# A change to a kernel

A Trainium2 kernel in Tile for eight cores. Each change is traced through the code before it is run; then its result is given, and at the end why.

## The inputs

From the reference program:

~~~python
D_MODEL = 1024
BATCH = 1
SEQ = 256
DEPTH = 2
CHUNK = 64
PLE_DIM = 256
N_MIXERS = 2
N_LAYERS_A = (DEPTH + 1) // 2
N_LAYERS_B = DEPTH // 2
EPS = 1e-6
GMLP_BLOCK = 128
GMLP_DIM = 2 * D_MODEL
GMLP_GROUPS = 8
GMLP_GROUP_DIM = GMLP_DIM // GMLP_GROUPS
MLSTM_INNER = 2 * D_MODEL
MLSTM_HEADS = 8
MLSTM_HEAD_DIM = MLSTM_INNER // MLSTM_HEADS
MLSTM_CONV = 4
QKV_BLOCK = 4
QKV_NBLK = MLSTM_INNER // QKV_BLOCK
D_FF = 2816
N_EXPERTS = 8
TOP_K = 2
kernel_name = 'hybrid_gmlp_mlstm_moe_streaming'
~~~

The reference program's inputs, by name, type and shape, before any split over the cores:

~~~text
x: bfloat16 [1, 256, 1024]
p: bfloat16 [2, 1, 256, 256]
norm_mix: bfloat16 [2, 1024]
norm_ffn: bfloat16 [2, 1024]
norm_ple: bfloat16 [2, 1024]
norm_final: bfloat16 [1024]
ga_w_in: bfloat16 [1, 1024, 4096]
ga_ln_g: bfloat16 [1, 2048]
ga_ln_b: bfloat16 [1, 2048]
ga_w_s: bfloat16 [1, 8, 128, 128]
ga_b_s: bfloat16 [1, 8, 128]
ga_w_out: bfloat16 [1, 2048, 1024]
mb_w_in: bfloat16 [1, 1024, 4096]
mb_conv_w: bfloat16 [1, 4, 2048]
mb_conv_b: bfloat16 [1, 2048]
mb_wq: bfloat16 [1, 512, 4, 4]
mb_wk: bfloat16 [1, 512, 4, 4]
mb_wv: bfloat16 [1, 512, 4, 4]
mb_w_gate: bfloat16 [1, 6144, 16]
mb_b_gate: bfloat16 [1, 16]
mb_norm_g: bfloat16 [1, 2048]
mb_skip: bfloat16 [1, 2048]
mb_w_out: bfloat16 [1, 2048, 1024]
fd_w_gate: bfloat16 [1, 1024, 2816]
fd_w_up: bfloat16 [1, 1024, 2816]
fd_w_down: bfloat16 [1, 2816, 1024]
fe_router: bfloat16 [1, 1024, 8]
fe_w_gate: bfloat16 [1, 8, 1024, 2816]
fe_w_up: bfloat16 [1, 8, 1024, 2816]
fe_w_down: bfloat16 [1, 8, 2816, 1024]
ple_w_proj: bfloat16 [2, 256, 1024]
ple_w_gate: bfloat16 [2, 1024, 1024]
~~~

## The kernel

This version passes the check below. Parts that the changes do not touch are left out, as marked.

~~~python
import concourse.bass as bass
from concourse import mybir
C8 = ("core_a", "core_b", "hbm")
GROUPS = [list(range(8))]
BF = mybir.dt.bfloat16
F32 = mybir.dt.float32
I32 = mybir.dt.int32
ALU = mybir.AluOpType
ACT = mybir.ActivationFunctionType
AX = mybir.AxisListType
EPS = 1e-6
CAP = 128
CAP1 = 100
PBYTES = 46 * 1024
REGIONS = {
    "a": "x_tok h_tok x_oc vg uT ctb vh gT gt1 lbf bsf onf rsw lbr bsr ws wT aT sg0 sg1 vst vsr t1_0 t1_1",
    "b": "zc zt sxT xcT qT kT va xmT gpart grecv zer tri Mr W PT hn oT o1 gs sgx",
    "c": "x5g e5 embg x6g th6 s6 hs y esg0 esg1 eat0 eat1 xgf htb hb hrt sel selw swT rtf x5t x6 iota lgr ext osel osw oyb oat osg oswT",
}
def input_shard_spec():
    return {
        "norm_ffn": (None, C8),
# ... lines 23 to 47 left out
def kernel(tc, ins, outs):
    nc = tc.nc
    V, A, P, T, S = nc.vector, nc.scalar, nc.gpsimd, nc.tensor, nc.sync
    out = outs[0]
    from contextlib import ExitStack
    with ExitStack() as st:
# ... lines 54 to 57 left out
        def ps(shape, dt=F32):
            return pp.tile(shape, dt, name="ps", tag="ps")
        slots, cursor = {}, {"p": 0, "a": 0, "b": 0, "c": 0}
        region = {n: r for r, names in REGIONS.items() for n in names.split()}
        def sbt(shape, dt, name, tag=None):
            size = 2 if dt == BF else 4
            for d in shape[1:]:
                size *= d
            size = (size + 31) // 32 * 32
            key = tag or name
            if key not in slots:
                r = region.get(key, "p")
                slots[key] = (cursor[r] + (0 if r == "p" else PBYTES), size)
                cursor[r] += size
                assert r != "p" or cursor[r] <= PBYTES, cursor
            off, cap = slots[key]
            assert size <= cap, name
            return sb.tile(shape, dt, name=name, offset=off)
        def wtile(shape, off, name):
            return wp.tile(shape, BF, name=name, offset=off)
        pend = []
        def load(o, i):
            d = S.dma_start(out=o, in_=i)
            for g in pend:
                tc.add_manual_dep(
                    d.ins, g.ins.name,
                    mybir.DependencyInfo(mybir.DependencyClass.Sync, mybir.DependencyReason.DATA), reason="pace")
            return d
        def gate(inst):
            pend.clear()
            pend.append(inst)
# ... lines 89 to 118 left out
        def preload(func):
            A.activation(out=warm[:], in_=epst[:], func=func)
        def busy_pe(n):
            wps = ps([128, 512])
            for _ in range(n):
                T.matmul(wps[:], lhsT=ones[:], rhs=wsrc[:], start=True, stop=True)
        preload(ACT.Sqrt)
        busy_pe(5)
        ws = sbt([128, 128], BF, "ws")
        P.dma_start(out=ws[:], in_=ins["ga_w_s"][0, 0])
# ... lines 129 to 162 left out
        def load_fd():
            load(fdg[:], ins["fd_w_gate"][0].rearrange("(c p) f -> p c f", p=128))
            load(fdu[:], ins["fd_w_up"][0].rearrange("(c p) f -> p c f", p=128))
        def load_fdd():
            load(fdd[:, 0:2, :], ins["fd_w_down"][0, 0:256, :].rearrange("(c p) f -> p c f", p=128))
        pw, pj = [], []
        p_tok = sbt([128, 2, 2, 256], BF, "p_tok")
        def load_ple(l):
            off = (41984, 47104)[l]
            pw.append(wtile([128, 8, 128], off, f"pw{l}"))
            pj.append(wtile([128, 2, 128], off + 2048, f"pj{l}"))
            if l == 0:
                load(p_tok[:], ins["p"].rearrange("l o (b t) f -> t (l o b) f", b=2).rearrange("t (l b) f -> t l b f", l=2))
            load(pj[l][:], ins["ple_w_proj"][l].rearrange("(c p) f -> p c f", p=128))
            load(pw[l][:], ins["ple_w_gate"][l].rearrange("(c p) f -> p c f", p=128))
# ... lines 178 to 180 left out
        def load_mlstm():
            wgv = ins["mb_w_gate"][0].rearrange("(k r) g -> k r g", k=3)
            for k in range(3):
                load(wgt[:, k], wgv[k, bass.ds(pid * 256, 256), :].rearrange("(c p) g -> p c g", p=128))
            mv = ins["mb_w_in"][0].rearrange("(c p) f -> p c f", p=128)
            for xz in range(2):
                load(min_[:, :, xz, :], mv[:, :, bass.ds(pid * 256 + xz * 2048, 256)])
            load(mout[:], ins["mb_w_out"][0].rearrange("(c p) f -> p c f", p=128))
        NCH, NA = 11, 7
# ... lines 190 to 213 left out
        def rsqrt(o, i, scale=1.0, bias=None):
            A.activation(out=o, in_=i, func=ACT.Sqrt, scale=scale, bias=epst[:] if bias is None else bias)
            V.reciprocal(o, o)
        na = sbt([128, 2], F32, "na")
        nb = sbt([128, 2], F32, "nb")
        def newton_rsqrt(y, v):
            V.tensor_scalar(out=y.bitcast(I32), in0=v.bitcast(I32), scalar1=-0.5, scalar2=1597463007.0, op0=ALU.mult, op1=ALU.add)
            for src, dst, c in ((y, nb[:], -3.0), (nb[:], y, -12.0)):
                for b in range(2):
                    V.scalar_tensor_tensor(out=na[:, b:b + 1], in0=src[:, b:b + 1], scalar=src[:, b:b + 1], in1=v[:, b:b + 1],
                                           op0=ALU.mult, op1=ALU.mult)
                V.scalar_tensor_tensor(out=dst, in0=na[:], scalar=c, in1=src, op0=ALU.add, op1=ALU.mult)
        HB = [slice(0, 128), slice(128, 256)]
        class Norm:
            def __init__(self, gcol, name, smul=1.0, early=None, busy=2):
                self.gcol, self.smul, self.early, self.busy = gcol, smul, early, busy
                self.xg = sbt([128, 256], BF, "xg")
                self.sq = sbt([128, 256], BF, "sq")
                self.sp = sbt([128, 2], F32, "sp")
                self.x = sbt([128, 256], F32, name, tag="x" + str(int(name[1]) % 2))
                self.hr = sbt([128, 8, 256], BF, "hr", tag="hT2" if int(name[1]) % 2 else "hT")
                self.sr = sbt([128, 8, 2], F32, "sr")
                self.outs = [self.hr, self.sr]
                self.nsem = 3
            def half(self, cc, sems, b, xr):
                h = HB[b]
                V.tensor_scalar(out=self.xg[:, h], in0=xr[b][:], scalar1=self.gcol, scalar2=None, op0=ALU.mult)
                A.activation(out=self.sq[:, h], in_=xr[b][:], func=ACT.Square)
                cc.remote_dma_broadcast_einops(self.hr[:, :, h], self.xg[:, h], remote_sem=sems[b], repeat="R p t -> S p R t")
            def finish(self, cc, sems, xr, fill):
# ... lines 244 to 253 left out
                cc.wait_inc(sems[0], 16, acquire=[self.hr[:, :, HB[0]]])
                busy_pe(self.busy)
                if self.early:
                    self.early(self.hr)
# ... lines 258 to 260 left out
        def project(w, a, x, nxt, fill=None, fill2=None, busy=3, after=None, extra=None, begun=None):
# ... lines 262 to 264 left out
            def begin():
                for b in range(2):
                    xr.append(ps([128, 128]))
                    T.matmul(xr[b][:], lhsT=identf[:], rhs=x[:, HB[b]], start=True, stop=False)
            n = len(w)
            nm = 2 if extra is None else 4
            def products(po, q, ab, first):
                for m in range(nm):
                    for k in range(n):
                        T.matmul(po[:, m], lhsT=w[k][:, (nm * q + m) * 128:(nm * q + m + 1) * 128], rhs=ab[k],
                                 start=k == 0 and first, stop=k == n - 1 and (first or m == nm - 1))
            if extra is None:
                begin()
            with tc.collective(replica_groups=GROUPS, shared_outs=[recv[:]] + [o[:] for o in nxt.outs], sems=2 + nxt.nsem) as cc:
# ... lines 279 to 297 left out
                if extra is not None:
                    begin()
                busy_pe(busy)
                if fill:
                    fill()
# ... lines 303 to 307 left out
                for b in range(2):
# ... lines 309 to 311 left out
                    if b == 0:
                        busy_pe(1)
                return nxt.finish(cc, cc.sems[2:], xr, fill2)
        def rstd_of(sr, act=None):
            v = sbt([128, 2], F32, "rv")
            V.tensor_reduce(out=v[:], in_=sr[:].rearrange("p r b -> p b r"), axis=AX.X, op=ALU.add)
            r = sbt([128, 2], F32, "rstd")
            if act is None:
                newton_rsqrt(r[:], v[:])
            else:
                A.activation(out=r[:], in_=v[:], func=ACT.Sqrt)
                preload(act)
                V.reciprocal(r[:], r[:])
            return r
        def row_of(r, eng=None):
            r_ps = ps([128, 256])
            for b in range(2):
                T.matmul(r_ps[:, b * 128:(b + 1) * 128], lhsT=r[:, b:b + 1].broadcast_to([128, 128]), rhs=identf[:], start=True, stop=True)
            row = sbt([128, 256], F32, "row")
            if eng is None:
                A.activation(out=row[:], in_=r_ps[:], func=ACT.Copy)
            else:
                V.tensor_copy(row[:], r_ps[:])
            return row
# ... lines 336 to 354 left out
        T.transpose(w_ps[:], ws[:], ident[:])
        busy_pe(3)
        V.reciprocal(rs0[:], rs0[:])
        preload(ACT.Gelu)
# ... lines 359 to 413 left out
        for ct in range(2):
            for k in range(8):
                T.matmul(u_ps[ct][:], lhsT=gin[:, k, 0, ct * 128:(ct + 1) * 128], rhs=hT[:, k, :], start=k == 0, stop=k == 7)
        for ct in range(2):
# ... lines 418 to 420 left out
        def col(i):
            return pb[:, i:i + 1]
# ... lines 423 to 426 left out
        for b in range(2):
            T.transpose(xo_ps[:, b * 128:(b + 1) * 128], x_oc[:, b], ident[:])
        busy_pe(4)
        vh = sbt([128, 2, 256], BF, "vh")
        for b in range(2):
            V.bn_aggr(out=mv2[:, b], in_=vsr[:, :, b, :])
        V.tensor_scalar(out=vrv[:], in0=mv2[:, :, 1], scalar1=EPS, scalar2=256.0, op0=ALU.add, op1=ALU.mult)
        V.tensor_tensor(out=uT[:, 0], in0=u_ps[0][:], in1=row0[:], op=ALU.mult)
# ... lines 435 to 448 left out
        for b in range(2):
# ... lines 450 to 454 left out
            V.tensor_tensor(out=gT[:, :, HB[b]], in0=gt1[:, b], in1=uT[:, :, HB[b]], op=ALU.mult)
        busy_pe(2)
        def bdm(i, ct):
            return bd[:, i, ct].rearrange("p n j -> p (n j)")
# ... lines 459 to 461 left out
        def dg_prep():
            for j in range(4):
                for ct in range(2):
                    V.tensor_scalar(out=dg[:, j, ct], in0=ident[:], scalar1=col(CW + 2 * j + ct), scalar2=None, op0=ALU.mult)
        def gate_prep():
            for i in range(3):
                t_ps = ps([128, 2, 128], BF)
                for ct in range(2):
                    T.transpose(t_ps[:, ct], bdm(i, ct), ident[:])
                A.activation(out=bdT[:, 2 * i:2 * i + 2], in_=t_ps[:], func=ACT.Copy)
        def gate_mul():
            G_ps = ps([128, 2, 2, 16])
            for ct in range(2):
                T.matmul(G_ps[:, 0, ct], lhsT=bdT[:, 0 + ct], rhs=wgt[:, 0, ct], start=True, stop=False)
                T.matmul(G_ps[:, 0, ct], lhsT=bdT[:, 2 + ct], rhs=wgt[:, 1, ct], start=False, stop=True)
                T.matmul(G_ps[:, 1, ct], lhsT=bdT[:, 4 + ct], rhs=wgt[:, 2, ct], start=True, stop=True)
            A.activation(out=Gw[:], in_=G_ps[:], func=ACT.Copy)
# ... lines 479 to 482 left out
        FT = [(0, 128), (128, 128), (256, 96)]
        gps = {}
        ple_ps = [[], []]
        def ple_mm(l, hr, b):
            g_ps = ps([128, 128])
            ple_ps[l].append(g_ps)
            for k in range(8):
                T.matmul(g_ps[:], lhsT=hr[:, k, HB[b]], rhs=pw[l][:, k], start=k == 0, stop=k == 7)
        def ffn_early(hr):
            for i in range(2):
                gps[i, 0] = ps([128, 256])
                for k in range(8):
                    T.matmul(gps[i, 0][:, HB[0]], lhsT=(fdg, fdu)[i][:, k, 0:128], rhs=hr[:, k, HB[0]], start=k == 0, stop=k == 7)
# ... lines 496 to 498 left out
        gate(w)
        P.tensor_scalar(out=hng[:], in0=pb[:, NG:NG + 2], scalar1=0.5, scalar2=None, op0=ALU.mult)
        P.tensor_scalar(out=hsk[:], in0=pb[:, SK:SK + 2], scalar1=0.5, scalar2=None, op0=ALU.mult)
        P.memset(xmT[:, :, 0:4], 0.0)
        P.memset(va[:, :, 256:257], 1.0)
        load_ple(0)
        load_fdd()
        load_mlstm()
        hr, sr, x1 = n1.hr, n1.sr, n1.x
        FT = [(0, 128), (128, 128), (256, 96)]
        aT = sbt([128, 3, 256], BF, "aT")
        emb = []
        pT = sbt([128, 2, 2, 256], BF, "pT")
        def emb_t(l):
            for c in range(2):
                pt2 = ps([128, 2, 128], BF)
                for b in range(2):
                    T.transpose(pt2[:, b], p_tok[:, l, b, c * 128:(c + 1) * 128], ident[:])
                A.activation(out=pT[:, l, c].rearrange("p (b t) -> p b t", b=2), in_=pt2[:], func=ACT.Copy)
        def emb_e(l):
            e_ps = ps([128, 2, 128])
            for b in range(2):
                for k in range(2):
                    T.matmul(e_ps[:, b], lhsT=pT[:, l, k, b * 128:(b + 1) * 128], rhs=pj[l][:, k], start=k == 0, stop=k == 1)
            e = sbt([128, 2, 128], F32, f"emb{l}")
            A.activation(out=e[:], in_=e_ps[:], func=ACT.Copy, scale=0.5)
            emb.append(e)
        def ffn_mm(i, m, h):
            f0, fn = FT[m]
            if (i, m) not in gps:
                gps[i, m] = ps([128, 256])
            for k in range(8):
                T.matmul(gps[i, m][0:fn, h], lhsT=(fdg, fdu)[i][:, k, f0:f0 + fn], rhs=hr[:, k, h], start=k == 0, stop=k == 7)
        sgs = {}
        def ffn_gate(m):
            fn = FT[m][1]
            t1 = sbt([128, 256], F32, f"t1_{m}", tag=("t1_0", "t1_1", "gt1")[m])
            V.tensor_tensor(out=t1[0:fn], in0=gps[0, m][0:fn], in1=row[0:fn], op=ALU.mult)
            sg = sgs[m] = sbt([128, 256], F32, f"sg{m}", tag=("sg0", "sg1", "vg")[m])
            A.activation(out=sg[0:fn], in_=t1[0:fn], func=ACT.Silu)
        def ffn_rows(m):
            fn = FT[m][1]
            V.tensor_tensor(out=sgs[m][0:fn], in0=sgs[m][0:fn], in1=row[0:fn], op=ALU.mult)
        def ffn_out(m, h=slice(0, 256)):
            fn = FT[m][1]
            V.tensor_tensor(out=aT[0:fn, m, h], in0=sgs[m][0:fn, h], in1=gps[1, m][0:fn, h], op=ALU.mult)
        ffn_mm(0, 0, HB[1])
        row = row_of(rstd_of(sr, ACT.Silu))
        ffn_mm(1, 0, HB[1])
        ALLT = slice(0, 256)
        ffn_mm(0, 1, ALLT)
        ffn_mm(0, 2, ALLT)
        ffn_mm(1, 1, ALLT)
        ffn_mm(1, 2, ALLT)
        ffn_gate(0)
        ffn_gate(1)
        ffn_rows(0)
        ffn_out(0)
        ffn_rows(1)
        ffn_gate(2)
        ffn_rows(2)
        ffn_out(1)
        for b in range(2):
            ffn_out(2, HB[b])
        emb_t(0)
        n2 = Norm(col(NP), "x2", 1024.0, early=lambda hr: ple_mm(0, hr, 0))
        w = project([fdd[0:fn, m] for m, (f0, fn) in enumerate(FT)],
                    lambda b: [aT[0:fn, m, HB[b]] for m, (f0, fn) in enumerate(FT)], x1, n2, lambda: (emb_e(0), gate_prep(), dg_prep()), gate_mul, 1, lambda: load_piece(1))
        gate(w)
        load_piece(4)
        hr, sr, x2 = n2.hr, n2.sr, n2.x
        def ple(l, hr, sr, dt, use, e):
            ple_mm(l, hr, 1)
            g_ps = ple_ps[l]
            busy_pe(3)
            r = rstd_of(sr)
            th = sbt([128, 2, 128], F32, "th")
            t2 = sbt([128, 2, 128], dt, f"t2_{l}")
            for b in range(2):
                A.activation(out=th[:, b], in_=g_ps[b][:], func=ACT.Tanh, scale=r[:, b:b + 1])
            if l == 0:
                preload(ACT.Sqrt)
            for b in range(2):
                V.scalar_tensor_tensor(out=t2[:, b], in0=th[:, b], scalar=1.0, in1=e[:, b], op0=ALU.add, op1=ALU.mult)
                if l:
                    use(b, th, t2[:, b])
            if l == 0:
                for b in range(2):
                    use(b, t2[:, b])
                busy_pe(4)
            return th
        m_pss = []
        def lstm_early(hr):
            for ct in range(2):
                m_pss.append(ps([128, 256]))
                m_part(hr, ct, 0)
        def m_part(hr, ct, b):
            for k in range(8):
                T.matmul(m_pss[ct][:, HB[b]], lhsT=min_[:, k, 0, ct * 128:(ct + 1) * 128], rhs=hr[:, k, HB[b]], start=k == 0, stop=k == 7)
        n3 = Norm(col(NM1), "x3", early=lstm_early)
        x_ps = [ps([128, 128]) for _ in range(2)]
        with tc.collective(replica_groups=GROUPS, shared_outs=[o[:] for o in n3.outs], sems=3) as cc:
            for b in range(2):
                T.matmul(x_ps[b][:], lhsT=identf[:], rhs=x2[:, HB[b]], start=True, stop=False)
            def use3(b, t2):
                T.matmul(x_ps[b][:], lhsT=t2, rhs=ident[:], start=False, stop=True)
                n3.half(cc, cc.sems, b, x_ps)
            ple(0, hr, sr, BF, use3, emb[0])
            w = n3.finish(cc, cc.sems, x_ps, None)
        gate(w)
        load_piece(7)
        hr, sr, x3 = n3.hr, n3.sr, n3.x
        m_part(hr, 0, 1)
        row = row_of(rstd_of(sr, ACT.Silu), V)
        m_part(hr, 1, 1)
        for ct in range(2):
            V.tensor_tensor(out=xmT[:, ct, 4:260], in0=m_pss[ct][:], in1=row[:], op=ALU.mult)
        z_pss = [ps([128, 256]) for _ in range(2)]
        def z_proj(ct, ks=range(8)):
            for k in ks:
                T.matmul(z_pss[ct][:], lhsT=min_[:, k, 1, ct * 128:(ct + 1) * 128], rhs=hr[:, k, :], start=k == 0, stop=k == 7)
        zt = sbt([128, 2, 256], F32, "zt")
        xcT = sbt([128, 2, 256], BF, "xcT")
        for ct in range(2):
            c_ps = ps([128, 256])
            for j in range(4):
                T.matmul(c_ps[:], lhsT=dg[:, j, ct], rhs=xmT[:, ct, 1 + j:257 + j], start=j == 0, stop=j == 3)
            A.activation(out=xcT[:, ct], in_=c_ps[:], func=ACT.Silu, bias=col(CB + ct))
        preload(ACT.Softplus)
        ga_ps = ps([128, 2, 16])
        for b in range(2):
            T.matmul(ga_ps[:, b], lhsT=ones[0:1, :], rhs=b8[:], start=b == 0, stop=False)
        for b in range(2):
            for ct in range(2):
                T.matmul(ga_ps[:, b], lhsT=xmT[:, ct, 4 + b * 128:4 + (b + 1) * 128], rhs=Gw[:, 1, ct], start=False, stop=False)
        zer = sbt([128, 256], F32, "zer")
        P.memset(zer[:], 0.0)
        tri = sbt([128, 128], F32, "tri")
        P.affine_select(out=tri[:], in_=onesf[:], pattern=[[1, 128]], compare_op=ALU.is_ge, fill=0.0, base=0,
                        channel_multiplier=-1)
        vv = []
        for j in range(2):
            v_ps = ps([128, 256])
            vv.append(v_ps)
            for ct in range(2):
                T.matmul(v_ps[:, ct * 128:(ct + 1) * 128], lhsT=xmT[:, ct, 4 + j * 128:4 + (j + 1) * 128], rhs=bdm(2, ct),
                         start=True, stop=True)
        for ct in range(2):
            for b in range(2):
                T.matmul(ga_ps[:, b], lhsT=xcT[:, ct, HB[b]], rhs=Gw[:, 0, ct], start=False, stop=ct == 1 and b == 1)
        gpart = sbt([128, 8, 4], F32, "gpart")
        w = V.tensor_copy(gpart[:].rearrange("p s (g b) -> p b g s", b=2), ga_ps[:].rearrange("p b (g s) -> p b g s", s=8))
        grecv = sbt([128, 8, 4], F32, "grecv")
        with tc.collective(replica_groups=GROUPS, shared_outs=[grecv[:]], sems=1) as cc:
            inc = cc.remote_dma_broadcast_einops(grecv[:], gpart[:], remote_sem=cc.sems[0], rearrange="R p S t -> S p R t")
            cc.wait_inc(cc.sems[0], inc, acquire=[grecv[:]])
        gate(w)
        load_piece(13)
        sxT = sbt([128, 2, 256], F32, "sxT")
        for ct in range(2):
            P.tensor_scalar(out=sxT[:, ct], in0=xcT[:, ct], scalar1=hsk[:, ct:ct + 1], scalar2=None, op0=ALU.mult)
        qT = sbt([128, 2, 256], BF, "qT")
        kT = sbt([128, 2, 256], BF, "kT")
        kps = []
        for ct in range(2):
            q_ps = ps([128, 2, 256])
            T.matmul(q_ps[:, 0], lhsT=bq[:, ct], rhs=xcT[:, ct], start=True, stop=True)
            T.matmul(q_ps[:, 1], lhsT=bdm(1, ct), rhs=xcT[:, ct], start=True, stop=True)
            A.activation(out=qT[:, ct], in_=q_ps[:, 0], func=ACT.Copy)
            kps.append(q_ps)
        z_proj(0)
        gsum = sbt([128, 4], F32, "gsum")
        V.tensor_reduce(out=gsum[:], in_=grecv[:].rearrange("p r t -> p t r"), axis=AX.X, op=ALU.add)
        for ct in range(2):
            V.tensor_copy(kT[:, ct], kps[ct][:, 1])
        for j in range(2):
            V.tensor_copy(va[:, j, 0:256], vv[j][:])
        fcol = sbt([128, 2], F32, "fcol")
        A.activation(out=fcol[:], in_=gsum[:, 2:4], func=ACT.Softplus, scale=-1.0)
        preload(ACT.Exp)
        zc = sbt([128, 1, 256], F32, "zc")
        A.activation(out=zc[:, 0], in_=z_pss[0][:], func=ACT.Copy)
        P.tensor_tensor(out=zt[:, 0], in0=zc[:, 0], in1=row[:], op=ALU.mult)
        ar_ps = ps([128, 256])
        for k, (h, c, m) in enumerate(((0, gsum[:, 0:1], identf), (1, gsum[:, 1:2], identf), (0, fcol[:, 0:1], tri),
                                       (1, fcol[:, 0:1], onesf), (1, fcol[:, 1:2], tri))):
            T.matmul(ar_ps[:, HB[h]], lhsT=c.broadcast_to([128, 128]), rhs=m[:], start=k == 0, stop=k == 4)
        bc_ps = ps([128, 2])
        for k, (h, m, c) in enumerate(((0, tri, fcol[:, 0:1]), (1, onesf, fcol[:, 0:1]), (1, tri, fcol[:, 1:2]))):
            T.matmul(bc_ps[:, h:h + 1], lhsT=m[:], rhs=c, start=k == 0, stop=k == 2)
        sT = [ps([128, 256]) for _ in range(2)]
        for j in range(2):
            for ct in range(2):
                T.matmul(sT[j][:, j * 128:], lhsT=kT[:, ct, j * 128:(j + 1) * 128], rhs=qT[:, ct, j * 128:], start=ct == 0, stop=ct == 1)
        z_proj(1, range(4))
        Mr = sbt([128, 256], F32, "Mr")
        V.tensor_tensor_scan(out=Mr[:], data0=ar_ps[:], data1=zer[:], initial=0.0, op0=ALU.max, op1=ALU.max)
        acol = sbt([128, 4], F32, "acol")
        bcol = sbt([128, 2], F32, "bcol")
        V.tensor_tensor(out=acol[:, 0:2], in0=bc_ps[:], in1=gsum[:, 0:2], op=ALU.add)
        V.tensor_copy(bcol[:], bc_ps[:])
        z_proj(1, range(4, 8))
        busy_pe(2)
        PT = sbt([128, 2, 256], BF, "PT")
        W = sbt([128, 2, 256], F32, "W")
        for j in range(2):
            V.tensor_tensor(out=W[:, j, j * 128:], in0=cmask[:, 0:256 - j * 128], in1=Mr[:, j * 128:], op=ALU.subtract)
            A.activation(out=W[:, j, j * 128:], in_=W[:, j, j * 128:], func=ACT.Exp, bias=acol[:, j:j + 1])
        for j in range(2):
            V.tensor_tensor(out=PT[:, j, j * 128:], in0=sT[j][:, j * 128:], in1=W[:, j, j * 128:], op=ALU.mult)
        V.tensor_tensor(out=zt[:, 1], in0=z_pss[1][:], in1=row[:], op=ALU.mult)
        mc_ps = ps([128, 2])
        for j in range(2):
            T.matmul(mc_ps[:, j:j + 1], lhsT=Mr[0:1, HB[j]], rhs=onesf[0:1, 0:1], start=True, stop=True)
        for ct in range(2):
            A.activation(out=zt[:, ct], in_=zt[:, ct], func=ACT.Tanh, scale=0.5)
        for j in range(2):
            A.activation(out=acol[:, 2 + j:3 + j], in_=mc_ps[:, j:j + 1], func=ACT.Exp, scale=-1.0, bias=bcol[:, j:j + 1])
        preload(ACT.Sqrt)
        gs = sbt([128, 2, 256], F32, "gs")
        for ct in range(2):
            P.tensor_scalar(out=gs[:, ct], in0=zt[:, ct], scalar1=hng[:, ct:ct + 1], scalar2=hng[:, ct:ct + 1], op0=ALU.mult, op1=ALU.add)
        sgx = sbt([128, 2, 256], BF, "sgx")
        def skip_term(ct):
            V.scalar_tensor_tensor(out=sgx[:, ct], in0=zt[:, ct], scalar=1.0, in1=sxT[:, ct], op0=ALU.add, op1=ALU.mult)
        skip_term(0)
        skip_term(1)
        qn_ps = ps([128, 2])
        n_ps = [ps([128, 256]) for _ in range(2)]
        for i in range(2):
            for j in range(i + 1):
                T.matmul(n_ps[i][:], lhsT=PT[:, j, HB[i]], rhs=va[:, j, 0:256], start=j == 0, stop=j == i)
            for j in range(i + 1):
                T.matmul(qn_ps[:, i:i + 1], lhsT=PT[:, j, HB[i]], rhs=va[:, j, 256:257], start=j == 0, stop=j == i)
        mpo = [ps([128, 2, 128]) for _ in range(4)]
        for q in range(4):
            for m in range(2):
                for ct in range(2):
                    T.matmul(mpo[q][:, m], lhsT=mout[:, ct, (2 * q + m) * 128:(2 * q + m + 1) * 128], rhs=sgx[:, ct, HB[0]],
                             start=ct == 0 and m == 0, stop=False)
        busy_pe(5)
        hn = sbt([128, 2, 256], BF, "hn")
        nst = sbt([128, 2, 6], F32, "nst")
        nmv = sbt([128, 2, 2], F32, "nmv")
        den = sbt([128, 2], F32, "den")
        for i in range(2):
            V.bn_stats(out=nst[:, i], in_=n_ps[i][:])
        V.scalar_tensor_tensor(out=den[:], in0=qn_ps[:], scalar=-1.0, in1=acol[:, 2:4], op0=ALU.mult, op1=ALU.max)
        V.bn_aggr(out=nmv[:, 0], in_=nst[:, 0])
        V.tensor_tensor(out=den[:], in0=den[:], in1=qn_ps[:], op=ALU.max)
        V.bn_aggr(out=nmv[:, 1], in_=nst[:, 1])
        V.scalar_tensor_tensor(out=den[:], in0=den[:], scalar=EPS, in1=den[:], op0=ALU.mult, op1=ALU.mult)
        V.tensor_tensor(out=den[:], in0=den[:], in1=nmv[:, :, 1], op=ALU.add)
        A.activation(out=den[:], in_=den[:], func=ACT.Sqrt)
        V.reciprocal(den[:], den[:])
        oT = sbt([128, 2, 256], BF, "oT")
        o1 = sbt([128, 2, 128], F32, "o1")
        nmd = sbt([128, 1], F32, "nmd")
        V.scalar_tensor_tensor(out=nmd[:], in0=nmv[:, 1, 0:1], scalar=-1.0, in1=den[:, 1:2], op0=ALU.mult, op1=ALU.mult)
        V.tensor_scalar(out=hn[:, 0], in0=n_ps[0][:], scalar1=nmv[:, 0, 0:1], scalar2=den[:, 0:1], op0=ALU.subtract, op1=ALU.mult)
        A.activation(out=hn[:, 1], in_=n_ps[1][:], func=ACT.Identity, scale=den[:, 1:2], bias=nmd[:])
        for i in range(2):
            hT_ps = ps([128, 2, 128], BF)
            for ct in range(2):
                T.transpose(hT_ps[:, ct], hn[:, i, ct * 128:(ct + 1) * 128], ident[:])
            if i == 0:
                V.tensor_tensor(out=oT[:, :, HB[i]], in0=hT_ps[:], in1=gs[:, :, HB[i]], op=ALU.mult)
            else:
                V.tensor_tensor(out=o1[:], in0=hT_ps[:], in1=gs[:, :, HB[i]], op=ALU.mult)
                V.tensor_tensor(out=oT[:, :, HB[i]], in0=o1[:], in1=sgx[:, :, HB[i]], op=ALU.add)
        triu = sbt([128, 128], BF, "triu")
        P.affine_select(out=triu[:], in_=ones[:], pattern=[[1, 128]], compare_op=ALU.is_gt, fill=0.0, base=0,
                        channel_multiplier=-1)
        ext = sbt([128, 8, 256], BF, "ext")
        P.memset(ext[:], 0.0)
        iota = sbt([128, CAP], F32, "iota")
        P.iota(iota[:], pattern=[[1, CAP]], base=0, channel_multiplier=0, allow_small_or_imprecise_dtypes=True)
        rtf = sbt([128, 8], F32, "rtf")
        P.tensor_copy(rtf[:], rtb[:])
        x4 = sbt([128, 256], F32, "x4", tag="x0")
        hrt = sbt([128, 8, 2, 128], BF, "hrt")
        lgr = sbt([128, 8, 18], F32, "lgr")
        gfb = sbt([128, 128], F32, "gfb")
        class Route:
            outs, nsem = [lgr, hrt], 3
            def __init__(self):
                self.xgf = sbt([128, 256], F32, "xgf")
                self.hb = sbt([128, 256], BF, "hb")
                self.sq = sbt([128, 256], BF, "sq")
                self.htb = sbt([128, 2, 128], BF, "htb")
                self.lgp = sbt([128, 18], F32, "lgp")
            def half(self, cc, sems, b, xr):
                h = HB[b]
                A.activation(out=self.xgf[:, h], in_=xr[b][:], func=ACT.Copy, scale=col(NF + 1))
                A.activation(out=self.sq[:, h], in_=xr[b][:], func=ACT.Square)
                V.tensor_scalar(out=self.hb[:, h], in0=xr[b][:], scalar1=col(NF + 1), scalar2=None, op0=ALU.mult)
            def finish(self, cc, sems, xr, fill):
                ht_ps = [ps([128, 128], BF) for _ in range(2)]
                lg_ps = ps([128, 9, 2])
                for b in range(2):
                    T.matmul(lg_ps[:, 0:8, b], lhsT=self.xgf[:, HB[b]], rhs=rtf[:], start=True, stop=True)
                for b in range(2):
                    T.matmul(lg_ps[:, 8:9, b], lhsT=self.sq[:, HB[b]], rhs=ones[:, 0:1], start=True, stop=True)
                w = V.tensor_copy(self.lgp[:].rearrange("p (e b) -> p e b", b=2), lg_ps[:])
                cc.remote_dma_broadcast_einops(lgr[:], self.lgp[:], remote_sem=sems[0], repeat="R p f -> S p R f")
                for b in range(2):
                    T.transpose(ht_ps[b][:], self.hb[:, HB[b]], ident[:])
                    V.tensor_copy(self.htb[:, b], ht_ps[b][:])
                cc.remote_dma_broadcast_einops(hrt[:], self.htb[:], remote_sem=sems[1], repeat="R p b f -> S p R b f")
                for b in range(2):
                    A.activation(out=x4[:, HB[b]], in_=xr[b][:], func=ACT.Copy)
                emb_t(1)
                gf_ps = ps([128, 128])
                T.matmul(gf_ps[:], lhsT=ones[0:1, :], rhs=gfr[:], start=True, stop=True)
                V.tensor_copy(gfb[:], gf_ps[:])
                busy_pe(4)
                cc.wait_inc(sems[0], 16, acquire=[lgr[:]])
                cc.wait_inc(sems[1], 16, acquire=[hrt[:]])
                return w
        w = project([mout[:, 0], mout[:, 1]], lambda b: [oT[:, ct, HB[b]] for ct in range(2)], x3, Route(),
                    after=lambda: load_piece(3), begun=mpo)
        gate(w)
        load_piece(100)
        ls = sbt([128, 9, 2], F32, "ls")
        V.tensor_reduce(out=ls[:].rearrange("p e b -> p (e b)"), in_=lgr[:].rearrange("p r f -> p f r"), axis=AX.X, op=ALU.add)
        top = sbt([128, 2, 8], F32, "top")
        r4 = sbt([128, 2], F32, "rstd")
        A.activation(out=r4[:], in_=ls[:, 8], func=ACT.Sqrt, scale=1.0 / 1024, bias=epst[:])
        preload(ACT.Silu)
        lo8 = sbt([128, 8, 2], F32, "lo8")
        V.tensor_tensor(out=lo8[:], in0=ls[:, 0:8, :], in1=oh[:].unsqueeze(2).broadcast_to([128, 8, 2]), op=ALU.mult)
        lo = sbt([128, 2], F32, "lo")
        for b in range(2):
            V.max(out=top[:, b], in_=ls[:, 0:8, b])
        V.tensor_reduce(out=lo[:], in_=lo8[:].rearrange("p e b -> p b e"), axis=AX.X, op=ALU.add)
        mkf = sbt([128, 2], F32, "mkf")
        mk = sbt([128, 2], BF, "mk")
        V.tensor_tensor(out=mk[:], in0=lo[:], in1=top[:, :, 1], op=ALU.is_ge)
        V.tensor_tensor(out=mkf[:], in0=lo[:], in1=top[:, :, 1], op=ALU.is_ge)
        mkr = sbt([128, 2], F32, "mkr")
        V.reciprocal(r4[:], r4[:])
        V.tensor_tensor(out=mkr[:], in0=mkf[:], in1=r4[:], op=ALU.mult)
        rk_ps = ps([128, 2])
        cn_ps = ps([128, 1])
        T.matmul(rk_ps[:, 0:1], lhsT=triu[:], rhs=mk[:, 0:1], start=True, stop=True)
        T.matmul(rk_ps[:, 1:2], lhsT=triu[:], rhs=mk[:, 1:2], start=True, stop=False)
        T.matmul(rk_ps[:, 1:2], lhsT=ones[:], rhs=mk[:, 0:1], start=False, stop=True)
        rk = sbt([128, 2], F32, "rk")
        for b in range(2):
            T.matmul(cn_ps[:], lhsT=ones[:], rhs=mk[:, b:b + 1], start=b == 0, stop=b == 1)
        busy_pe(2)
        V.tensor_copy(rk[:], rk_ps[:])
        cni = sbt([128, 1], I32, "cni")
        V.tensor_copy(cni[:], cn_ps[:])
        selb = sbt([128, 2, CAP], BF, "sel")
        for b in range(2):
            V.tensor_scalar(out=selb[:, b], in0=iota[:], scalar1=rk[:, b:b + 1], scalar2=mkr[:, b:b + 1], op0=ALU.is_equal, op1=ALU.mult)
        hs = sbt([128, 8, CAP], BF, "hs")
        gus = [ps([128, 4, CAP]) for _ in range(2)]
        for q in range(4):
            hs_ps = ps([128, 2, CAP])
            for c in range(2):
                for b in range(2):
                    T.matmul(hs_ps[:, c], lhsT=hrt[:, q * 2 + c, b], rhs=selb[:, b], start=b == 0, stop=b == 1)
            if q % 2:
                A.activation(out=hs[:, q * 2:q * 2 + 2], in_=hs_ps[:], func=ACT.Copy)
            else:
                V.tensor_copy(hs[:, q * 2:q * 2 + 2], hs_ps[:])
        tt = sbt([128, 2], F32, "tt")
        def combine():
            V.tensor_tensor(out=tt[:], in0=top[:, :, 0], in1=top[:, :, 1], op=ALU.add)
            V.scalar_tensor_tensor(out=tt[:], in0=lo[:], scalar=2.0, in1=tt[:], op0=ALU.mult, op1=ALU.subtract)
            V.tensor_tensor(out=tt[:], in0=tt[:], in1=r4[:], op=ALU.mult)
            A.activation(out=tt[:], in_=tt[:], func=ACT.Tanh, scale=0.5)
            V.tensor_scalar(out=tt[:], in0=tt[:], scalar1=0.5, scalar2=0.5, op0=ALU.mult, op1=ALU.add)
            V.tensor_tensor(out=tt[:], in0=tt[:], in1=mkf[:], op=ALU.mult)
        def overflow():
            combine()
            ork = sbt([128, 2], F32, "ork")
            osel = sbt([128, 2, CAP], BF, "osel")
            osw = sbt([128, 2, CAP], BF, "osw")
            oswT = sbt([CAP, 2, 128], BF, "oswT")
            ohs = sbt([128, 8, CAP], BF, "ohs", tag="send")
            V.tensor_scalar(out=ork[:], in0=rk[:], scalar1=-float(CAP), scalar2=None, op0=ALU.add)
            oa, ob = ps([128, 512]), ps([128, 512])
            o_ps = oa[:, 0:256].rearrange("p (b t) -> p b t", b=2)
            for b in range(2):
                V.tensor_scalar(out=osel[:, b], in0=iota[:], scalar1=ork[:, b:b + 1], scalar2=mkr[:, b:b + 1], op0=ALU.is_equal, op1=ALU.mult)
                V.tensor_scalar(out=osw[:, b], in0=iota[:], scalar1=ork[:, b:b + 1], scalar2=tt[:, b:b + 1], op0=ALU.is_equal, op1=ALU.mult)
                T.matmul(o_ps[:, b], lhsT=osw[:, b], rhs=ident[:], start=True, stop=True)
            V.tensor_copy(oswT[:], o_ps)
            for q in range(2):
                g_ps = ob[:].rearrange("p (c n) -> p c n", c=4)
                for c in range(4):
                    for b in range(2):
                        T.matmul(g_ps[:, c], lhsT=hrt[:, q * 4 + c, b], rhs=osel[:, b], start=b == 0, stop=b == 1)
                V.tensor_copy(ohs[:, q * 4:q * 4 + 4], g_ps)
            oy = sbt([CAP, 1024], F32, "oy", tag="hT")
            V.memset(oy[:], 0.0)
            ow = sbt([128, 2, 8, 128], BF, "ow", tag="recv")
            od = sbt([128, 1024], BF, "od", tag="xd")
            with tc.For_i(0, 22) as i:
                S.dma_start(out=ow[:, 0], in_=eg_v[:, :, bass.ds(i * 128, 128)])
                S.dma_start(out=ow[:, 1], in_=eu_v[:, :, bass.ds(i * 128, 128)])
                S.dma_start(out=od[:], in_=ins["fe_w_down"][0, 0][bass.ds(i * 128, 128), :])
                o2 = oa[:, 0:256].rearrange("p (u n) -> p u n", u=2)
                for u in range(2):
                    for k in range(8):
                        T.matmul(o2[:, u], lhsT=ow[:, u, k], rhs=ohs[:, k], start=k == 0, stop=k == 7)
                osg = sbt([128, CAP], F32, "osg")
                A.activation(out=osg[:], in_=o2[:, 0], func=ACT.Silu)
                oat = sbt([128, CAP], BF, "oat")
                V.tensor_tensor(out=oat[:], in0=osg[:], in1=o2[:, 1], op=ALU.mult)
                for q in range(2):
                    o_y = ob
                    T.matmul(o_y[:], lhsT=oat[:], rhs=od[:, q * 512:(q + 1) * 512], start=True, stop=True)
                    V.tensor_tensor(out=oy[:, q * 512:(q + 1) * 512], in0=oy[:, q * 512:(q + 1) * 512], in1=o_y[:], op=ALU.add)
            oyb = sbt([CAP, 1024], BF, "oyb")
            V.tensor_copy(oyb[:], oy[:])
            for m in range(8):
                e_ps = (oa, ob)[m % 2][:, 0:256].rearrange("p (b t) -> p b t", b=2)
                T.matmul(e_ps, lhsT=oyb[:, m * 128:(m + 1) * 128], rhs=oswT[:], start=True, stop=True)
                V.tensor_copy(ext[:, m].rearrange("p (b t) -> p b t", b=2), e_ps)
        y_ps = [ps([CAP, 256]) for _ in range(4)]
        ats = []
        def up(j, n):
            for i in range(2):
                for m in range(2):
                    for k in range(8):
                        T.matmul(gus[j % 2][:, i * 2 + m, 0:n], lhsT=chunks[j][i][:, k, m * 128:(m + 1) * 128], rhs=hs[:, k, 0:n],
                                 start=k == 0, stop=k == 7)
        def act(j):
            gu = gus[j % 2]
            sg = sbt([128, 2, CAP], F32, f"esg{j % 2}")
            A.activation(out=sg[:], in_=gu[:, 0:2], func=ACT.Silu)
            at = sbt([128, 2, CAP], BF, f"eat{j % 2}")
            V.tensor_tensor(out=at[:], in0=sg[:], in1=gu[:, 2:4], op=ALU.mult)
            ats.append(at)
        def down(j):
            for hh in range(4):
                for m in range(2):
                    T.matmul(y_ps[hh][:], lhsT=ats[j][:, m], rhs=chunks[j][2][m][:, hh * 256:(hh + 1) * 256],
                             start=j == 0 and m == 0, stop=j == NCH - 1 and m == 1)
        up(0, CAP)
        count = nc.values_load(cni[0:1, 0:1], min_val=0, max_val=256)
        act(0)
        up(1, CAP)
        with tc.If(count > CAP):
            overflow()
        down(0)
        act(1)
        selw = sbt([128, 2, CAP], BF, "selw")
        swT = sbt([CAP, 256], BF, "swT")
        for j in range(2, NCH):
            with tc.If(count > CAP1) as many:
# ... lines 954 to 976 left out
        def emb_last():
            emb_e(1)
            P.tensor_tensor(out=embg[:], in0=emb[1][:], in1=gfb[:].unsqueeze(1).broadcast_to([128, 2, 128]), op=ALU.mult)
# ... lines 980 to 982 left out
        def turn5():
            x5_ps = ps([128, 2, 128])
            for b in range(2):
                T.matmul(x5_ps[:, b], lhsT=n5.x[:, HB[b]], rhs=identf[:], start=True, stop=True)
            A.activation(out=x5t[:], in_=x5_ps[:], func=ACT.Copy)
            P.tensor_tensor(out=x5g[:], in0=x5t[:], in1=gfb[:].unsqueeze(1).broadcast_to([128, 2, 128]), op=ALU.mult)
# ... lines 989 to 997 left out
            def use6(b, th, t2):
                V.scalar_tensor_tensor(out=x6[:, b], in0=th[:, b], scalar=1.0, in1=emb[1][:, b], op0=ALU.add, op1=ALU.mult)
                V.tensor_tensor(out=x6g[:, b], in0=x5g[:, b], in1=t2, op=ALU.add)
                cc.remote_dma_broadcast_einops(yr[:, :, b], x6g[:, b], remote_sem=cc.sems[b], repeat="R p f -> S p R f")
                V.tensor_tensor(out=x6[:, b], in0=x5t[:, b], in1=x6[:, b], op=ALU.add)
# ... lines 1003 to 1011 left out
        V.tensor_reduce(out=v6[:], in_=s6r[:].rearrange("p r b -> p b r"), axis=AX.X, op=ALU.add)
# ... lines 1013 to 1020 left out
~~~

## The check

Each version is built for the chip and then run in the instruction-level simulator with its race detector on. The run must end, and the outputs must be finite and agree with the reference within bounds. A version can fail by a data race, a semaphore race, a deadlock, NaN or inf, wrong values, a read of memory that it has not written, or a refusal by the build. The simulator fills memory that was never written with NaN and refuses most reads of bytes that still belong to an earlier tile. Tile gives a tile its slot at its first write; tiles of one tag take their slots in the order in which the code first writes them, while other ready work may be reordered; a deadlock over slots is found when the kernel is built.

## Change 1, to the kernel above

~~~diff
--- before.py
+++ after.py
@@ -696,9 +696,7 @@
         acol = sbt([128, 4], F32, "acol")
         bcol = sbt([128, 2], F32, "bcol")
         V.tensor_tensor(out=acol[:, 0:2], in0=bc_ps[:], in1=gsum[:, 0:2], op=ALU.add)
-        V.tensor_copy(bcol[:], bc_ps[:])
         z_proj(1, range(4, 8))
-        busy_pe(2)
         PT = sbt([128, 2, 256], BF, "PT")
         W = sbt([128, 2, 256], F32, "W")
         for j in range(2):
@@ -707,6 +705,7 @@
         for j in range(2):
             V.tensor_tensor(out=PT[:, j, j * 128:], in0=sT[j][:, j * 128:], in1=W[:, j, j * 128:], op=ALU.mult)
         V.tensor_tensor(out=zt[:, 1], in0=z_pss[1][:], in1=row[:], op=ALU.mult)
+        V.tensor_copy(bcol[:], bc_ps[:])
         mc_ps = ps([128, 2])
         for j in range(2):
             T.matmul(mc_ps[:, j:j + 1], lhsT=Mr[0:1, HB[j]], rhs=onesf[0:1, 0:1], start=True, stop=True)
@@ -722,7 +721,6 @@
         def skip_term(ct):
             V.scalar_tensor_tensor(out=sgx[:, ct], in0=zt[:, ct], scalar=1.0, in1=sxT[:, ct], op0=ALU.add, op1=ALU.mult)
         skip_term(0)
-        skip_term(1)
         qn_ps = ps([128, 2])
         n_ps = [ps([128, 256]) for _ in range(2)]
         for i in range(2):
@@ -731,12 +729,13 @@
             for j in range(i + 1):
                 T.matmul(qn_ps[:, i:i + 1], lhsT=PT[:, j, HB[i]], rhs=va[:, j, 256:257], start=j == 0, stop=j == i)
         mpo = [ps([128, 2, 128]) for _ in range(4)]
-        for q in range(4):
-            for m in range(2):
-                for ct in range(2):
+        for ct in range(2):
+            for q in range(4):
+                for m in range(2):
                     T.matmul(mpo[q][:, m], lhsT=mout[:, ct, (2 * q + m) * 128:(2 * q + m + 1) * 128], rhs=sgx[:, ct, HB[0]],
                              start=ct == 0 and m == 0, stop=False)
-        busy_pe(5)
+            if ct == 0:
+                busy_pe(5)
         hn = sbt([128, 2, 256], BF, "hn")
         nst = sbt([128, 2, 6], F32, "nst")
         nmv = sbt([128, 2, 2], F32, "nmv")
@@ -750,6 +749,7 @@
         V.scalar_tensor_tensor(out=den[:], in0=den[:], scalar=EPS, in1=den[:], op0=ALU.mult, op1=ALU.mult)
         V.tensor_tensor(out=den[:], in0=den[:], in1=nmv[:, :, 1], op=ALU.add)
         A.activation(out=den[:], in_=den[:], func=ACT.Sqrt)
+        skip_term(1)
         V.reciprocal(den[:], den[:])
         oT = sbt([128, 2, 256], BF, "oT")
         o1 = sbt([128, 2, 128], F32, "o1")
~~~

### Trace

1. The hunks, in order.
 - `V.tensor_copy(bcol[:], bc_ps[:])` leaves its place after `acol[:, 0:2]`; `busy_pe(2)` is removed (one "ps" tile, two dummy matmuls).
 - The `bcol` copy returns after the `zt[:, 1]` multiply and before `mc_ps`.
 - `skip_term(1)`, which writes `sgx[:, 1]`, leaves its place after `skip_term(0)`.
 - The `mpo` loops become `ct`, `q`, `m`; `busy_pe(5)` moves between `ct == 0` and `ct == 1`. Four PSUM tiles, `mout`, `sgx[:, ct, HB[0]]`.
 - `skip_term(1)` returns after `A.activation(out=den[:], ..., func=ACT.Sqrt)`.

2. `bcol`: does any reader now come before its write? The only printed reader is `bias=bcol[:]` sliced as `bcol[:, j:j + 1]` in the `acol[:, 2 + j:3 + j]` Exp. That stands after `mc_ps` and after the Tanh pair, so the copy is still earlier in the code.

3. Does holding `bc_ps` longer close a cycle over "ps" slots? The next tile first written after it in this stretch is `mc_ps`, once `sT` and `z_pss[1]` have their slots. The accesses that free `bc_ps`, `sT` and `z_pss[1]` are V ops: the `PT` multiplies, the `zt[:, 1]` multiply and the `bcol` copy. They need `Mr`, `W`, `acol[:, 0:2]`, `row`, none of which needs `mc_ps`. No cycle arises there, and removing `busy_pe(2)` takes one request away. Its matmuls carry no data; `wps` is read by nobody.

4. `mpo` accumulation by hand. For q=0: (ct 0, m 0) has `start=True`, which clears the bank's bits and overwrites columns 0 to 127; (ct 0, m 1) has start False, finds bits clear and overwrites columns 128 to 255; (ct 1, m 0) and (ct 1, m 1) find bits set and add. q=3 runs alike in its own tile. `first_mm` clears only its own 2 KiB bank, as the Trainium skill's PSUM page states, so the `start=True` matmuls of `busy_pe(5)` in another bank do no harm between the two ct trips. The reordering of the sums is sound.

5. Slots there: `n_ps` 2, `qn_ps` 1, `mpo` 4 and `wps` 1 make 8 tiles, the number that stood at the old `busy_pe(5)` as well. The first writes keep their order: `mpo[0]` to `mpo[3]`, then `wps`.

6. Who writes `sgx[:, 1]` before the `ct == 1` matmuls? The code order is now: `skip_term(0)`; matmuls of `n_ps` and `qn_ps`; ct=0 matmuls with `rhs=sgx[:, 0, HB[0]]`; `busy_pe(5)`; ct=1 matmuls with `rhs=sgx[:, 1, HB[0]]`, eight of them; then `bn_stats`, `den`, Sqrt; then `skip_term(1)`. The only printed writer of those bytes is `V.scalar_tensor_tensor(out=sgx[:, ct], ...)` with ct=1, later in the code.

7. Could the later write still be ordered ahead of the reads? Dependencies follow the order in which accesses are traced. A read traced before the write makes the write wait on the read (WAR), not the reverse. So each ct=1 matmul has nothing to wait for on `sgx[:, 1]`, and `skip_term(1)` waits for them. This makes no deadlock and no race: the order is fixed, and it is the wrong one.

8. What do the bytes hold? `sgx` is [128, 2, 256] BF, 1024 bytes per partition, placed in region "b", which starts at `PBYTES` as "a" and "c" do. Only its first 512 bytes, ct=0, have been written by `skip_term(0)`. The 256 bytes read at ct=1 are either never written (NaN fill) or an earlier tile's, for instance one of region "a". Both are reads that the check rejects. Nothing else in `REGIONS` uses the tag "sgx".

9. Remaining place: `skip_term(1)` after Sqrt reads `zt[:, 1]` after Tanh and `sxT[:, 1]`; the `oT` add reads `sgx[:, :, HB[1]]` later. Both are ordered. How `project` treats `begun` is partly left out and is not needed.

10. Weighing: the slot and accumulation questions close; step 6 is certain on every schedule. NaN or wrong sums in `mpo` would be only a consequence of that read. The forecast is that the version fails at the ct=1 matmuls, reading `sgx[:, 1, HB[0]]` before anything has written it.

Verdict before the run: it reads memory that it has not written, or goes out of bounds (chance of passing: 3 in 100).

### Result

The version read memory that it had not written, or went out of bounds.

~~~text
concourse.bass_interp.WorkerFailure: Worker process crashed during simulation: 1 (exit code 1), 2 (exit code 1), 3 (exit code 1), 4 (exit code 1), 5 (exit code 1), 6 (exit code 1), 7 (exit code 1), 8 (exit code 1)
Worker 1 raised RuntimeError: Attempt to read data for sbuf tensor sgx_1068 (id: 152) accessed memory that's potentially conflicting with
- gT_361 (line 75, id: 66)
(The other workers' errors are in this exception's `raised`, and on stderr.)
~~~

## Trying a fix

Step 6 found it: the ct=1 matmuls are traced before `skip_term(1)`. The message's `sgx_1068` (id 152) is their operand `sgx[:, 1, HB[0]]`; `gT_361` (id 66, line 75, the placement in `sbt`) is the region "a" tile whose bytes lie there, as step 8 allowed.

~~~diff
--- before.py
+++ after.py
@@ -730,11 +730,11 @@
                 T.matmul(qn_ps[:, i:i + 1], lhsT=PT[:, j, HB[i]], rhs=va[:, j, 256:257], start=j == 0, stop=j == i)
         mpo = [ps([128, 2, 128]) for _ in range(4)]
-        for ct in range(2):
+        def mpo_part(ct):
             for q in range(4):
                 for m in range(2):
                     T.matmul(mpo[q][:, m], lhsT=mout[:, ct, (2 * q + m) * 128:(2 * q + m + 1) * 128], rhs=sgx[:, ct, HB[0]],
                              start=ct == 0 and m == 0, stop=False)
-            if ct == 0:
-                busy_pe(5)
+        mpo_part(0)
+        busy_pe(5)
         hn = sbt([128, 2, 256], BF, "hn")
         nst = sbt([128, 2, 6], F32, "nst")
@@ -751,4 +751,5 @@
         A.activation(out=den[:], in_=den[:], func=ACT.Sqrt)
         skip_term(1)
+        mpo_part(1)
         V.reciprocal(den[:], den[:])
         oT = sbt([128, 2, 256], BF, "oT")
~~~

The eight ct=1 matmuls now follow `skip_term(1)` in the code and wait for its write, so no reader of `sgx[:, 1]` precedes it. They need nothing from the later transposes, so no cycle forms. The "ps" tiles keep their count of 8 and the order of first writes. Each `mpo` bank still gets one `start=True`, at ct=0, m=0, and its sums close in `project`. The left-out use of `begun` is a small remaining risk. Chance of passing: 93 in 100.

The patched version passed the check.

The run confirms the cause and cures the fault; the patched version was not run on a chip. The late `skip_term(1)` and the `ct`-outer order are kept. Given up is the place of the `ct == 1` matmuls ahead of the `den` work: they now wait for `skip_term(1)`, which stands in the code after that work up to the Sqrt, though it needs none of its results. No other printed read of `sgx` needs mending. The forecast's "its sums close in `project`" rests partly on left-out lines.

## Why change 1 failed

The rule comes from the code and the stated check: a read traced before the write waits for nothing there, the later write waits for the read, and most reads of an earlier tile's bytes, this matmul operand's among them, are refused. In the starting kernel `skip_term(1)` stood before the `mpo` loops and protected these reads.

On a chip (not run) the same order would multiply whatever bytes lie there into `mpo`, so the sums would be wrong: real harm, beyond the checker's objection.

The trace in hindsight. The forecast of the trace was right. Steps 6 and 7 decided it, and both hold. The recount agrees: 4 × 2 = 8 matmuls at `ct == 1`, 1024 bytes per partition for `sgx`, 512 of them written by `skip_term(0)`, 256 read by `HB[0]`, and 2 + 1 + 4 + 1 = 8 PSUM tiles. Step 8 left open whether the bytes were never written or an earlier tile's; the result settles that they conflict with a region "a" tile, as the step suggested. Step 9 set aside the left-out part of `project`, and the finding does not rest on it. The patched version passed with that part unchanged.

To carry over. When a producer such as `skip_term(1)` is moved down to fill a gap, list every read of the slice it writes and check that each read that needs the new value still follows it in the code, including reads in a loop reordered by the same change.
